# A change to a kernel

A Trainium2 kernel in raw Bass. Each change is traced through the code before it is run; then its result is given, and at the end why.

## The inputs

From the reference program:

~~~python
D_MODEL = 1024
BATCH = 1
SEQ = 256
DEPTH = 1
EPS = 1e-6
GRID_W = 64
D_MIX = D_MODEL
GLA_HEADS = 4
GLA_DK = 64
GLA_DV = 128
GLA_KEY_WIDTH = GLA_HEADS * GLA_DK
GLA_WIDTH = GLA_HEADS * GLA_DV
GLA_GATE_RANK = 16
GLA_GATE_NORM = 16.0
GLA_CHUNK = 64
ATT_HEADS = 8
ATT_KV_HEADS = 2
ATT_HEAD_DIM = 64
ATT_WIDTH = ATT_HEADS * ATT_HEAD_DIM
ATT_KV_WIDTH = ATT_KV_HEADS * ATT_HEAD_DIM
Q_BLOCK = 128
ROPE_THETA = 10000.0
N_GROUPS = 8
EXPERTS_PER_GROUP = 8
N_EXPERTS = N_GROUPS * EXPERTS_PER_GROUP
TOP_K = 2
D_EXPERT = 512
MOE_BLOCK = 128
IN_SIZES = (GLA_KEY_WIDTH, GLA_KEY_WIDTH, GLA_WIDTH, GLA_WIDTH,
            GLA_GATE_RANK, GLA_GATE_RANK,
            ATT_WIDTH, ATT_KV_WIDTH, ATT_KV_WIDTH)
D_IN = 2336
N_MEM = 256
NORM_EPS = 1e-6
NEG_INF = -1e30
MIX_WIDTH = D_MODEL
MOBA_WIDTH = MIX_WIDTH // 2
RET_WIDTH = MIX_WIDTH - MOBA_WIDTH
MOBA_HEAD_DIM = 64
MOBA_HEADS = MOBA_WIDTH // MOBA_HEAD_DIM
MOBA_BLOCK = 256
MOBA_TOPK = 3
MOBA_Q_BLOCK = 32
def setup_inputs(seed=0):
    out = dict(first_inputs(seed))
    for name, value in second_inputs(seed + 1).items():
        if name != "x":
            out[name + "_2"] = value
    return out
def setup_inputs(seed=0):
    import zlib
    import numpy as np
    out = dict(_drawn_inputs(seed))
    spreads = {}
    factors = {'gla_up_fwd_bias': 2.936,
     'gla_out_gain': 3.78,
     'q_norm_gain': 2.859,
     'k_norm_gain': 2.768,
     'b_group': 4.863,
     'b_expert': 5.897,
     'att_out_gain': 4.025,
     'norm2_gain': 2.816}
    for name, (base, spread) in spreads.items():
        noise = np.random.default_rng([zlib.crc32(name.encode()), seed]).standard_normal(out[name].shape)
        drawn = base * np.exp(spread * noise) if base else spread * noise
        out[name] = __import__('jax').numpy.asarray(drawn.astype(out[name].dtype))
    for name, factor in factors.items():
        out[name] = (out[name] * factor).astype(out[name].dtype)
    return out
~~~

## The kernel

This version passes the check below. Parts that the changes do not touch are left out, as marked.

~~~python
from contextlib import ExitStack
import numpy as np
import concourse.bass as bass
from concourse import mybir
F32 = mybir.dt.float32
I32 = mybir.dt.int32
ALU = mybir.AluOpType
ACT = mybir.ActivationFunctionType
AX = mybir.AxisListType
P = 128
SEQ, D = 256, 1024
TT = SEQ // P
# ... lines 13 to 16 left out
GQA_H, GQA_KV, HD = 8, 2, 64
# ... lines 18 to 27 left out
POST_RING = len(POST_SLOTS)
MOBA_H, RET_H, RET_DK, RET_DV = 8, 4, 64, 128
CROSS_H, CROSS_D = 4, 256
D_FF = 2816
KF = D_FF // P
# ... lines 33 to 39 stand in the diff
TOK = 32
BATCH = 4
NB = NE // BATCH
MAX_ROUNDS = SEQ // TOK
# ... lines 44 to 84 left out
    at, n = {}, 0
    for name, a in cols.items():
        at[name] = (n, n + a.shape[1])
# ... lines 88 to 111 left out
def build(nc, t_in, consts, out):
    c1_at, c2_at = consts["c1_at"], consts["c2_at"]
    with ExitStack() as ctx:
# ... lines 115 to 117 left out
        for signal, stages in (
                ("ss", "n1 mm att n2 fin pm om+pc oc+pf of"),
                ("rstd", "n1 mm gqa att n2 fin pm ret om+pc oc+pf of"),
                ("n", "mix mix2 pc pf"),
                ("tp", "n1 mm mix n2 pm mix2 pc pf"),
                ("Ta", "n1 mm mix n2 pm mix2 pc cmix pf"),
                ("Tv", "n1 mm mix n2 pm mix2 pc cmix pf")):
            base = 0
            for group in stages.split():
                names = group.split("+")
                for i, stage in enumerate(names):
                    counted[f"{stage}_{signal}"] = ("all_" + signal, base + i + 1 - len(names), len(names))
                base += (1 if group == "gqa" else TT) * len(names)
# ... lines 131 to 133 left out
        for signal, counts in (("mm", (10, 4, IN2_MM[6], 4, 9, 9)), ("ev0", (5, 2, IN2_EV[0][6], 2, 3, 3)),
                               ("ev1", (5, 2, IN2_EV[1][6], 2, 6, 6))):
            base = 0
            for stage, n in zip("in out in2 out2 cq co".split(), counts):
                if (stage, signal) != ("out", "ev0"):
                    counted[f"{stage}_{signal}"] = ("all_" + signal, base, 1)
                    base += n
        for signal in ("sc", "nm", "exp", "scaled", "ptp", "PT", "pv"):
            for stage, base in (("gqa", 0), ("moba", 8), ("cross", 14)):
# ... lines 143 to 149 stand in the diff
            counted[signal] = (name, base, 1)
        FIRST_QUARTERS = ("w1_first", "w1_second", "w1_third", "w1_in0")
        SUM_AT = {u: 4 * i for i, u in enumerate(IN2_SEVEN)}
        SUM_AT["cq"] = 4 * len(IN2_SEVEN)
        SUM_AT["co"] = SUM_AT["cq"] + 5
        counted["in2_T"], counted["down_T"] = ("down_T", 0, 1), ("down_T", SUM_AT["co"] + 5, 1)
        def in2_sum(u, part):
            return at("in2_T", SUM_AT[u] + 1 + ("t1", "t2", "b12", "t4", "rows").index(part))
        def cq_joined(part):
            return at("cq_ev1", 1 + ("u0", "P6", "P5", "P7", "P3", "P4").index(part))
        def co_joined(part):
            return at("co_ev1", 1 + ("P6", "P5", "P7", "P3", "u0", "P4").index(part))
# ... lines 162 to 170 left out
        def gs_at(stage, i):
            last = GU_SEVEN - 1
            if stage in ("p1", "silu11", "p7", "p5", "silu384"):
                return at("gs_act", 5 * i + 1 + ("p1", "silu11", "p7", "p5", "silu384").index(stage))
            if stage == "sums":
                return at("gs_dve", max(4 * i - 2, 1))
            return at("gs_dve", {"mult11": 4 * i + 3, "join": 4 * i + 4, "mult384": 4 * i + 5}[stage] - (i == last))
        for signal in ("moe_g", "moe_gu", "moe_d"):
            counted[signal] = (signal, 1, 1)
        def S(name):
            name = counted.get(name, (name,))[0]
            if name not in sems:
                sems[name] = ctx.enter_context(nc.semaphore(name))
            return sems[name]
        def at(name, value):
            _, base, stride = counted.get(name, (name, 0, 1))
            return S(name), base + stride * value
        ring = sb("ring", RING * SLOT)
        x = sb("x", TT * D).rearrange("p (t d) -> p t d", t=TT)
        xn = sb("xn", TT * D).rearrange("p (t d) -> p t d", t=TT)
# ... lines 191 to 194 left out
        big = sb("big", 6144)
        aux = sb("aux", 8192)
# ... lines 197 to 212 left out
        bank = [ctx.enter_context(nc.psum_tensor(f"bank{i}", [P, 512], F32)) for i in range(8)]
# ... lines 214 to 280 left out
        xn_flat = xn[:, :, :].rearrange("p t d -> p (t d)")
        c_kT = aux[:, 4096:6144].rearrange("p (k s) -> p k s", k=KD)
        c_v = aux[:, 0:2048].rearrange("p (t d) -> p t d", t=TT)
        mem = row_gain
        cv_weights = [aux[:, k * D:(k + 1) * D] for k in range(4)] + [xT_[:, 0:D], xT_[:, D:2 * D], mix_[:, 0:D], mix_[:, D:2 * D]]
        CV_COLS = CK_COLS = D // NB
        dead = c1_at["cum_f"][0]
        ck_weights = ([aux[:, 6144:7168], aux[:, 7168:8192], aux[:, 4096:5120], aux[:, 5120:6144], ck_rows[:, 0:D], ck_rows[:, D:2 * D],
                       row_gain[:, 0, :], c1[:, dead:dead + D]])
        moe_v = aux[:, 0:2 * D].rearrange("p (t d) -> p t d", t=TT)
        moe_k = aux[:, 6144:8192].rearrange("p (t d) -> p t d", t=TT)
# ... lines 292 to 294 left out
        mem_junk = aux[:, 1024:3072].rearrange("p (t d) -> p t d", t=TT)
# ... lines 296 to 300 left out
        in2_S = [aux[:, 2048 + 512 * m:2560 + 512 * m].rearrange("p (k s) -> p k s", k=4) for m in range(4)]
        in2_T = {1: [post_scratch[:, 1024 * m:1024 * (m + 1)] for m in range(3)]}
        in2_T[2] = in2_T[4] = [mix_[:, 0:1024], mix_[:, 1024:2048], c1[:, dead:dead + D]]
        in2_T[3] = in2_T[5] = [row_gain[:, 1, :], aux[:, 6144:7168], aux[:, 7168:8192]]
        in2_T["co"] = [big[:, 3072 + 1024 * m:3072 + 1024 * (m + 1)] for m in range(3)]
        in2_T["cq"] = [post_scratch[:, 1024 * m:1024 * (m + 1)] for m in range(1, 4)]
        SEVEN_UNIT = {"cq": 9, "co": 11}
# ... lines 308 to 316 left out
        probs2 = aux[:, 3072:3584].rearrange("p (i c) -> p i c", i=2)
        probsT2 = aux[:, 3584:4096].rearrange("p (i c) -> p i c", i=2)
        r_scores = post_scratch[:, 0:1536].rearrange("p (h c) -> p h c", h=RET_H)
        r_square = post_scratch[:, 2048:3072].rearrange("p (t c) -> p t c", t=TT)
        rope_tmp = xn_flat.rearrange("p (n t c) -> p n t c", n=4, t=TT)
        ret_o = xn_flat[:, 0:1024].rearrange("p (t c) -> p t c", t=TT)
        ret_g = xn_flat[:, 1024:2048].rearrange("p (t c) -> p t c", t=TT)
# ... lines 324 to 335 stand in the diff
        LAST_PARTS = [slice(512, 1024), slice(0, 256), slice(256, 512)]
        x_rows = t_in["x"][0].rearrange("(t p) d -> p t d", p=P)
        mem_rows = t_in["mem_2"][0].rearrange("(t p) d -> p t d", p=P)
        out_rows = out[0].rearrange("(t p) d -> p t d", p=P)
        def chunks(w):
            return w.rearrange("(k p) c -> p k c", p=P)
# ... lines 342 to 345 left out
        def cols_unit(w, c, signal, value):
            post.append((chunks(w)[:, :, c:c + 512], lambda s: s.rearrange("p (k c) -> p k c", k=KD), signal, value))
# ... lines 348 to 355 left out
        for u in range(N_GU):
            w = t_in["w_gate_up_2"][0]
            post.append(((chunks(w)[:, :, GU_COLS * u:GU_COLS * (u + 1)],
                          chunks(w)[:, :, D_FF + GU_COLS * u:D_FF + GU_COLS * (u + 1)]),
                         lambda s: s.rearrange("p (k w c) -> p k w c", k=KD, w=2),
                         *(("gu_mm", 2 * u + 2) if u < GU_FIRST else ("gs_mm", 7 * (u - GU_FIRST) + 7))))
        for n, kn in enumerate(DOWN_UNITS):
            post.append((chunks(t_in["w_down_2"][0])[:, 4 * n:4 * n + kn, :],
                         lambda s, m=kn: s[:, 0:m * D].rearrange("p (k c) -> p k c", k=m), "down_mm", n + 1))
        def in2_parts(u):
            w = post_slot(SEVEN_UNIT.get(u, u)).rearrange("p (j k n c) -> p j k n c", j=2, k=4, n=2)
            return ([w[:, j, :, n, :] for j in range(2) for n in range(2)],
                    [v.rearrange("p (k c) -> p k c", k=4) for v in in2_T[u]])
        def gate_up_parts(i):
            w = post_slot(12 + GU_FIRST + i).rearrange("p (j k w n c) -> p j k w n c", j=2, k=4, w=2, n=2)
            return ([w[:, j, :, :, n, :] for j in range(2) for n in range(2)],
                    [gs_T[i % 2][:, 1024 * m:1024 * (m + 1)].rearrange("p (k w c) -> p k w c", k=4, w=2) for m in range(3)])
        def gate_up_bank(i, m):
            return bank[(4 * (i + 1) + m) % 7][:, 0:SEQ]
        def gate_up_buffers(i):
            b = (xn_flat[:, 0:1536], aux[:, 6144:7680])[i % 2]
            return ([b[:, SEQ * m:SEQ * (m + 1)] for m in range(3)], b[:, 768:1536].rearrange("p (m w c) -> p m w c", m=3, w=2),
                    xn_flat[:, 1536 + P * (i % 2):1536 + P * (i % 2 + 1)])
        gs_T = [aux[:, 0:3072], aux[:, 3072:6144]]
        spare = c1[:, c1_at["cum_f"][0]:c1_at["cum_f"][0] + 1024]
        gs_S = [v.rearrange("p (k s) -> p k s", k=4) for v in (spare[:, 0:512], spare[:, 512:1024], row_gain[:, 1, 0:512], row_gain[:, 1, 512:1024])]
        gs_x = [[xT[:, 4 * j:4 * j + 4, t * P:(t + 1) * P] for j in range(2)] for t in range(TT)]
        def down_parts(n):
            h = DOWN_UNITS[n] // 2
            w = post_slot(G_DOWN + n)[:, 0:2 * h * D].rearrange("p (j k w c) -> p j k w c", j=2, k=h, w=2)
            sums = [down_T[n][:, 512 * h * i:512 * h * (i + 1)].rearrange("p (k c) -> p k c", k=h) for i in range(3)]
# ... lines 387 to 395 left out
        def post_wait(eng, u):
            eng.wait_ge(*at(f"w2_in{u % POST_RING}", 32 * (u // POST_RING + 1)))
        block = ctx.enter_context(nc.Block())
        @block.sync
        def _(sp):
            for t in range(TT):
                sp.dma_start(x[:, t, :], x_rows[:, t, :]).then_inc(S(f"x_in{t}"), 16)
            for g, (c, n) in enumerate(IN_UNITS):
                src = chunks(t_in["w_in"][0])[:, :, c:c + n]
                dst = slot(g)[:, 0:KD * n].rearrange("p (k c) -> p k c", k=KD)
                if g == 0:
                    for k, signal in enumerate(FIRST_QUARTERS):
                        sp.dma_start(dst[:, 2 * k:2 * k + 2, :], src[:, 2 * k:2 * k + 2, :]).then_inc(S(signal), 16)
# ... lines 409 to 431 left out
            def resident(dst, k, n, c, signal):
                sp.dma_start(dst.rearrange("p (k c) -> p k c", k=n), rows[:, k:k + n, c:c + D]).then_inc(S(signal), 16)
# ... lines 434 to 500 left out
        def _(pool):
# ... lines 502 to 517 left out
            def rstd(name, n, width, col, ready):
                pool.wait_ge(*at(f"{name}_ss", ready))
                pool.tensor_scalar(stat[:, col:col + n], stat[:, col:col + n], 1.0 / width, EPS, ALU.mult,
                                   ALU.add).then_inc(S("pool_chain"), 1)
# ... lines 522 to 580 left out
                rstd_tile("pf", t, 54)
            rstd_tile("of", 0, 56)
            pool.wait_ge(*at("last_ss", 2))
            pool.tensor_tensor(stat[:, 117:118], stat[:, 114:115], stat[:, 115:116], ALU.add).then_inc(S("pool_chain"), 1)
            pool.wait_ge(*at("pool_chain", pool_chain[0] + 1))
            pool.tensor_scalar(stat[:, 117:118], stat[:, 117:118], 1.0, EPS, ALU.mult, ALU.add).then_inc(S("pool_chain"), 1)
            pool.wait_ge(*at("pool_chain", pool_chain[0] + 2))
            pool.wait_ge(*at("last_ss", 3))
            pool.tensor_tensor(stat[:, 116:117], stat[:, 116:117], stat[:, 117:118], ALU.add).then_inc(S("pool_chain"), 1)
# ... lines 590 to 592 left out
        def _(pe):
            def transposes(name, src, t, b0=None):
                if b0 is None:
                    pe.wait_ge(*at(f"{name}_n", t + 1))
                    b0 = 4 + 2 * t
                for k in range(KD):
                    i = pe.transpose(bank[b0 + k // 4][:, (k % 4) * P:(k % 4 + 1) * P],
                                     src[:, t, k * P:(k + 1) * P], ident)
                i.then_inc(S(f"{name}_tp"), 1)
# ... lines 602 to 604 left out
            def wait_T(name, t):
                pe.wait_ge(*at(f"{name}_Ta", t + 1))
                pe.wait_ge(*at(f"{name}_Tv", t + 1))
# ... lines 608 to 965 left out
            with pe.Fori(0, rounds) as c, pe.Fori(0, NB) as b:
# ... lines 967 to 970 left out
                def hidden(part, q, dst, signal):
                    arrive(part, q)
                    w = slot(PRE_UNITS + MOE_UNITS.index((part, q))).rearrange("p (k c) -> p k c", k=KD)
                    for k in range(KD):
                        if (part, q, k) == ("gate", 0, 4):
                            pe.wait_ge(*at("moe_xg_v", it + 1))
                        for j in range(4):
                            i = pe.matmul(dst[TOK * j:TOK * (j + 1), 0:P], xg[:, k, TOK * q:TOK * (q + 1)],
                                          w[:, k, j * P:(j + 1) * P], start=(k == 0), stop=(k == KD - 1),
                                          tile_position=(0, TOK * j))
                    i.then_inc(S(signal), 1)
# ... lines 982 to 1041 left out
            def post_linear(name, T, lhsT, u, g):
                post_wait(pe, g)
                linear(name, T, lhsT, u, unit_of(g))
            def out_linear(name, T, g, next_T):
                for t in range(TT):
                    wait_T(T, t)
                    for u in range(2):
                        if t == 0:
                            post_wait(pe, g + u)
# ... lines 1051 to 1055 left out
            def in2_seven(u):
                (b11, b12, b21, b22), (t1, t2, t4) = in2_parts(u)
                s1, s2, s3, s4 = in2_S
                x00, x01, _, x11 = [gs_x[t][j] for t in range(TT) for j in range(2)]
                def block_product(b, left, right, first=True):
                    for k in range(4):
                        i = pe.matmul(in2_bank[u][b][:, 0:SEQ], left[:, k, :], right[:, k, :], start=(first and k == 0),
                                      stop=(k == 3), skip_group_check=not first)
                        if k == 3:
                            i.then_inc(S("in2_mm"), 1)
                        if k % 2 == 1:
                            yield
# ... lines 1068 to 1074 left out
                pe.wait_ge(*in2_sum(u, "t2"))
# ... lines 1076 to 1083 left out
                pe.wait_ge(*in2_sum(u, "b12"))
# ... lines 1085 to 1090 left out
                pe.wait_ge(*in2_sum(u, "t4"))
                yield from block_product(3, x11, t4, False)
            def in2_products():
                for u in range(6):
                    post_wait(pe, u)
# ... lines 1096 to 1228 left out
            post_wait(pe, 6)
# ... lines 1230 to 1242 left out
            post_wait(pe, 7)
# ... lines 1244 to 1255 left out
            def cq_products():
                (b11, b12, b21, b22), (t1, t2, t4) = in2_parts("cq")
                s1, s2, s3, s4 = in2_S
                x00, x01, _, x11 = [gs_x[t][j] for t in range(TT) for j in range(2)]
                def block_product(b, w, rows, first=True):
                    for m in range(2):
                        for k in range(4):
                            i = pe.matmul(bank[b][:, m * P:(m + 1) * P], w[:, k, m * P:(m + 1) * P], rows[:, k, :],
                                          start=(first and m == 0 and k == 0), stop=(k == 3), skip_group_check=True)
                    i.then_inc(S("cq_mm"), 1)
                wait_T("pc", 0)
                post_wait(pe, 8)
                linear_T("cq", 8, xT, 0, slice(0, P), None, out2_gone)
                post_wait(pe, 9)
                out2_gone(2)
                block_product(2, b11, x00)
                transposes("pc", xn, 1)
                pe.wait_ge(*at("cq_ev0", 1))
                block_product(2, b21, x01, False)
# ... lines 1275 to 1278 left out
                block_product(3, t2, s2)
                block_product(4, t1, s1)
                block_product(5, b12, s3)
                pe.wait_ge(*cq_joined("P5"))
                block_product(4, b22, s4, False)
                pe.wait_ge(*cq_joined("P7"))
                block_product(5, t4, x11, False)
            cq_products()
            pe.wait_ge(*at("ck_ev", 4))
# ... lines 1288 to 1294 stand in the diff
                        i = pe.matmul(bank[b][:, 0:SEQ], left[:, k, :], right[:, k, :], start=(first and k == 0),
                                      stop=(k == 3), skip_group_check=not first)
                    i.then_inc(S("co_mm"), 1)
                wait_T("cmix", 0)
                post_wait(pe, 11)
                block_product(3, x00, b11)
                post_wait(pe, 10)
                product("co", xT, 0, 0, unit_of(10))
                pe.wait_ge(*at("co_ev0", 1))
                block_product(3, x01, b21, False)
                wait_T("cmix", 1)
                pe.wait_ge(*in2_sum("co", "rows"))
                block_product(1, s2, t2)
                block_product(6, s1, t1)
                block_product(7, s3, b12)
                pe.wait_ge(*co_joined("P5"))
                block_product(6, s4, b22, False)
                product("co", xT, 0, 1, unit_of(10))
                transposes("pf", xn, 0)
                pe.wait_ge(*co_joined("P7"))
                block_product(7, x11, t4, False)
            co_products()
            def hidden(j, lo, hi):
                w = post_slot(12 + j // 2).rearrange("p (k w c) -> p k w c", k=KD, w=2)
                for gu in range(2):
                    for k in range(KD):
                        i = pe.matmul(bank[j % 4][:, gu * SEQ + lo:gu * SEQ + hi],
                                      w[:, k, gu, (j % 2) * P:(j % 2 + 1) * P],
# ... lines 1323 to 1345 stand in the diff
            def gate_up_products(i):
                (b11, b12, b21, b22), (t1, t2, t4) = gate_up_parts(i)
                s1, s2, s3, s4 = gs_S
                def block_product(m, left, right, first):
                    for k in range(4):
                        j = pe.matmul(gate_up_bank(i, m), left[:, k, :], right[:, k, :, :], start=(first and k == 0), stop=(k == 3),
                                      skip_group_check=not first)
                    j.then_inc(S("gs_mm"), 1)
                post_wait(pe, 12 + GU_FIRST + i)
# ... lines 1355 to 1375 stand in the diff
                w, (t1, t2, t4), (s1, s2, s3, s4), a = down_parts(n)
                left, right = {"P1": (a[0][0], w[:, 0, :, 0, :]), "P2": (a[0][1], w[:, 1, :, 0, :]), "P3": (s4, w[:, 1, :, 1, :]),
                               "P4": (a[1][1], t4), "P5": (s1, t1), "P6": (s2, t2), "P7": (s3, w[:, 0, :, 1, :])}[name]
                h = DOWN_UNITS[n] // 2
                for b, c in (P4_PARTS[lo:hi] if name == "P4" else [(DOWN_BANK[name], slice(0, 512))]):
# ... lines 1381 to 1384 left out
            for n in range(4):
                post_wait(pe, G_DOWN + n)
                pe.wait_ge(*at("ff_h", 4 * n + 4))
                pe.wait_ge(*at("down_T", n + 1))
                for name in DOWN_ORDER:
                    if (n, name) == (0, "P1"):
                        pe.wait_ge(*gs_at("join", GU_SEVEN - 2))
                    if (n, name) == (0, "P5"):
                        gate_up_turn(GU_SEVEN - 1)
                    if (n, name) == (0, "P4"):
                        pe.wait_ge(*at("ff_h", KF))
                    i = down_product(n, name)
                i.then_inc(S("down_mm"), 1)
            for n in (4, 5):
                post_wait(pe, G_DOWN + n)
                pe.wait_ge(*at("down_T", n + 1))
            for name in DOWN_ORDER[:-1]:
                down_product(4, name)
                down_product(5, name).then_inc(S("down_fin"), 1)
            for part in range(2):
                down_product(4, "P4", part, part + 1)
                down_product(5, "P4", part, part + 1).then_inc(S("down_fin"), 1)
        @block.scalar
        def _(act):
            A = nc.scalar.activation
            act_chain = [0]
            def link(i):
                i.then_inc(S("act_chain"), 1)
                act_chain[0] += 1
                act.wait_ge(*at("act_chain", act_chain[0]))
# ... lines 1415 to 1421 left out
            def evac_T(name, gain=None, dst=xT, tiles=range(TT), b0=(4, 6)):
                for t in tiles:
                    act.wait_ge(*at(f"{name}_tp", t + 1))
                    src = bank[b0[t]]
                    if gain is None:
                        i = A(dst[:, 0:4, t * P:(t + 1) * P], src[:, :].rearrange("p (k s) -> p k s", k=4), ACT.Copy)
                    else:
                        for k in range(4):
                            i = A(dst[:, k, t * P:(t + 1) * P], src[:, k * P:(k + 1) * P], ACT.Copy,
                                  scale=col_gain[:, gain, k:k + 1])
                    i.then_inc(S(f"{name}_Ta"), 1)
# ... lines 1433 to 1525 left out
            def silu_gate(t):
                act.wait_ge(*at(f"in_ev{t}", 5))
                A(gla_sg[:, t, :], proj[:, t, C_GG:C_GG + 512], ACT.Silu).then_inc(S("gg_silu"), 1)
# ... lines 1529 to 1557 left out
            with act.Fori(0, rounds) as c, act.Fori(0, NB) as b:
# ... lines 1559 to 1561 left out
                for q in range(BATCH):
# ... lines 1563 to 1571 left out
                    A(eg[:, q % 2, :], bank[q % 2][:, 0:P], ACT.Silu).then_inc(S("moe_e"), 1)
# ... lines 1573 to 1646 left out
            def gate(t):
                in2_ready(act, t, 5)
                A(ret_g[:, t, :], proj2[:, t, C_RG:C_RG + 512], ACT.Silu).then_inc(S("rg_silu"), 1)
# ... lines 1650 to 1665 left out
            def y_square(name, of, col, t):
                if name == "co":
                    act.wait_ge(*co_joined("P4" if t else "P3"))
                    act.wait_ge(*at("co_ev0", 3))
                else:
                    act.wait_ge(*at(f"{name}_ev{t}", 2))
                square(of, y, col, xn, t)
            def co_evac():
                act.wait_ge(*at("co_mm", 1))
                A(y[:, 0, 768:1024], bank[3][:, 0:SEQ], ACT.Copy)
                A(y[:, 1, 512:768], bank[3][:, 0:SEQ], ACT.Copy).then_inc(S("co_ev0"), 1)
                act.wait_ge(*at("co_mm", 2))
                A(y[:, 0, 0:512], bank[2][:, :], ACT.Copy).then_inc(S("co_ev0"), 1)
                act.wait_ge(*at("co_mm", 3))
                A(y[:, 0, 512:768], bank[3][:, 0:SEQ], ACT.Copy).then_inc(S("co_ev0"), 1)
            def y_and_next(name, of, col, nx, next_col, gain):
                if name == "co":
# ... lines 1683 to 1685 left out
                for t in range(TT):
                    y_square(name, of, col, t)
                    act.wait_ge(*at(f"{of}_x", t + 1))
                    square(nx, x, next_col, mix, t)
                    if (name, t) == ("out2", 1):
# ... lines 1691 to 1697 stand in the diff
                return c_qT[:, 4 + 2 * n:6 + 2 * n, t * P:(t + 1) * P]
            y_and_next("out2", "om", 48, "pc", 50, 3)
            act.wait_ge(*at("cq_mm", 2))
            A(cq_block(0, 0), bank_pair(2), ACT.Copy, scale=CROSS_D ** -0.5).then_inc(S("cq_ev0"), 1)
# ... lines 1702 to 1707 left out
            for n in range(TT * CROSS_H):
                act.wait_ge(*at("cross_nm", n + 1))
                if n >= 2:
                    act.wait_ge(*at("cross_ptp", n - 1))
                A(probs2[:, n % 2, :], bank[2 + n % 2][:, 0:SEQ], ACT.Exp, bias=negmax[:, n:n + 1],
                  accum_out=esum[:, n:n + 1]).then_inc(S("cross_exp"), 1)
                if n == 6:
# ... lines 1715 to 1723 stand in the diff
                A(quads[:, :, 0, :], quads[:, :, 0, :], ACT.Silu).then_inc(S("gs_act"), 1)
            def gate_up_turned(i):
# ... lines 1726 to 1738 stand in the diff
                A(e11, gate_up_bank(i, 0)[:, 0:P], ACT.Silu).then_inc(S("gs_act"), 1)
                act.wait_ge(*at("gs_mm", 7 * i + 4))
                A(p7, gate_up_bank(i, 2), ACT.Copy).then_inc(S("gs_act"), 1)
                if i >= 1:
                    gate_up_turned(i - 1)
                act.wait_ge(*at("gs_mm", 7 * i + 5))
# ... lines 1745 to 1747 left out
            act.wait_ge(*at("down_fin", 1))
            A(down_p1, DOWN_BANK["P1"][:, :], ACT.Copy).then_inc(S("down_p1"), 1)
            y_square("down", "of", 56, 0)
            for n, c in enumerate(LAST_PARTS):
                act.wait_ge(*at("down_ev1", n + 1))
                A(xn[:, 1, c], y[:, 1, c], ACT.Square, scale=D ** -0.5, accum_out=stat[:, 114 + n:115 + n]).then_inc(S("last_ss"), 1)
        @block.vector
        def _(dve):
            V = nc.vector
            dve_chain = [0]
            V.memset(xn[:, 0, 0:P], 0.0).then_inc(S("clock_in"), 1)
            def link(i):
                i.then_inc(S("dve_chain"), 1)
                dve_chain[0] += 1
                dve.wait_ge(*at("dve_chain", dve_chain[0]))
            def scaled(name, src, col, gain=None, dst=xn, signal=None, tiles=range(TT)):
                for t in tiles:
                    dve.wait_ge(*at(f"{name}_rstd", t + 1))
                    r = stat[:, col + t:col + t + 1]
                    if gain is None:
                        i = V.tensor_scalar(dst[:, t, :], src[:, t, :], r, None, ALU.mult)
                    else:
                        i = V.scalar_tensor_tensor(dst[:, t, :], src[:, t, :], r, gain, ALU.mult, ALU.mult)
                    i.then_inc(S(signal or f"{name}_n"), 1)
            def evac_T(name, gain=None, dst=xT, tiles=range(TT), b0=(4, 6)):
                for t in tiles:
                    dve.wait_ge(*at(f"{name}_tp", t + 1))
                    src = bank[b0[t] + 1]
                    if gain is None:
                        i = V.tensor_copy(dst[:, 4:8, t * P:(t + 1) * P], src[:, :].rearrange("p (k s) -> p k s", k=4))
                    else:
                        i = V.tensor_tensor(dst[:, 4:8, t * P:(t + 1) * P], src[:, :].rearrange("p (k s) -> p k s", k=4),
                                            col_gain[:, gain, 4:8].unsqueeze(2).to_broadcast([P, 4, P]), ALU.mult)
                    i.then_inc(S(f"{name}_Tv"), 1)
# ... lines 1782 to 1812 left out
            for a, b, g in ((0, GQA_H, 0), (GQA_H, NH, HD)):
                gain = qk_gain[:, g:g + HD].unsqueeze(1).unsqueeze(1).to_broadcast([P, TT, b - a, HD])
                i = V.tensor_tensor(qk[:, :, a:b, :], qk[:, :, a:b, :], gain, ALU.mult)
            link(i)
            for t in range(TT):
                dve.wait_ge(*at("gate_ln", t + 1))
                V.scalar_tensor_tensor(la[:, t, :], bank[6 + t][:, :], 0.0, gate_tmp[:, 0, t, :], ALU.min,
                                       ALU.subtract).then_inc(S("la"), 1)
# ... lines 1821 to 1889 left out
            def att_fold_squares(t):
# ... lines 1891 to 1893 left out
                V.tensor_tensor(q[:, 0, :], q[:, 0, :], q[:, 1, :], ALU.add).then_inc(S("att_folded"), 1)
# ... lines 1895 to 1901 left out
            def gla_squares_sum(t):
                dve.wait_ge(*at("gla_sq", 2 * (t + 1)))
                V.tensor_reduce(stat[:, 8 + 4 * t:12 + 4 * t], gate_tmp[:, 1, t, :].rearrange("p (h d) -> p h d", h=GLA_H),
                                AX.X, ALU.add).then_inc(S("gla_ss"), 1)
# ... lines 1906 to 2024 left out
            V.tensor_tensor(rg[0], lg, over(rs[0], NG), ALU.subtract).then_inc(S("route_d"), 1)
# ... lines 2026 to 2038 left out
            V.tensor_tensor(r8[2], r8[0], over(rs[1], EPG), ALU.subtract).then_inc(S("route_d"), 1)
# ... lines 2040 to 2060 left out
            with dve.Fori(0, rounds) as c:
                with dve.Fori(0, NB) as b:
# ... lines 2063 to 2093 left out
                    for n in range(4):
# ... lines 2095 to 2097 left out
                        V.tensor_tensor(xs, xs, bank[n][:, :], ALU.add).then_inc(S("moe_xadd"), 1)
                V.memset(first_round, 0.0)
                V.tensor_scalar(slots_now, slots_now, float(TOK), None, ALU.add).then_inc(S("moe_round"), 1)
# ... lines 2101 to 2114 left out
            evac_T("pm", 1)
            scaled("fin", x, 6, row_gain[:, 1, :], x, "x_final")
            def in2_sums(u, *parts):
                (b11, b12, b21, b22), (t1, t2, t4) = in2_parts(u)
                for part in parts:
                    if part == "t1":
                        post_wait(dve, SEVEN_UNIT.get(u, u))
                        V.tensor_tensor(t1, b12, b11, ALU.subtract).then_inc(S("in2_T"), 1)
                    elif part == "t2":
                        dve.wait_ge(*in2_sum(u, "t1"))
                        V.tensor_tensor(t2, b22, t1, ALU.subtract).then_inc(S("in2_T"), 1)
                    elif part == "b12":
                        V.tensor_tensor(b12, b22, b12, ALU.subtract).then_inc(S("in2_T"), 1)
                    else:
                        dve.wait_ge(*in2_sum(u, "t2"))
                        V.tensor_tensor(t4, b21, t2, ALU.subtract).then_inc(S("in2_T"), 1)
            def in2_seven(u, part):
                c, r = IN2_UNITS[u], [in2_scale[:, t:t + 1] for t in range(TT)]
                c12, c21, c22 = proj2[:, 0, c + SEQ:c + 2 * SEQ], proj2[:, 1, c:c + SEQ], proj2[:, 1, c + SEQ:c + 2 * SEQ]
                def joined(dst, b, s, a):
                    return V.scalar_tensor_tensor(dst, in2_bank[u][b][:, 0:SEQ], s, a, ALU.mult, ALU.add)
# ... lines 2136 to 2140 left out
                elif part == "P5":
# ... lines 2142 to 2144 left out
                elif part == "P7":
                    dve.wait_ge(*at("in2_mm", IN2_MM[u] + 5))
                    dve.wait_ge(*at("in2_ev1", IN2_EV[1][u] + 2))
                    joined(c22, 3, r[1], c22).then_inc(S("in2_ev1"), 1)
                elif part == "P3":
                    dve.wait_ge(*at("in2_mm", IN2_MM[u] + 6))
                    joined(c12, 2, r[0], c12).then_inc(S("in2_ev1"), 1)
# ... lines 2152 to 2162 stand in the diff
                return V.tensor_tensor(s4, gs_x[0][1], s2, ALU.subtract)
            row_sums("pm")
            in2_sums(1, "t1", "t2", "b12", "t4")
            def in2_evac(u):
# ... lines 2167 to 2172 left out
            def rope(c0, nh, hw, name, between=None):
# ... lines 2174 to 2183 left out
                link(V.tensor_tensor(lo, tmp[0], tmp[1], ALU.subtract))
                V.tensor_tensor(hi, tmp[2], tmp[3], ALU.add).then_inc(S("rope"), 1)
            def moba_max(n):
# ... lines 2187 to 2192 left out
                link(V.tensor_tensor(p, bank[2 + n % 2][:, :].rearrange("p (j s) -> p j s", s=w),
                                     C2("causal", 2 * P - w, 2 * P).unsqueeze(1).to_broadcast([P, len(heads), w]), ALU.add))
# ... lines 2195 to 2298 left out
            for t in range(TT):
                dve.wait_ge(*at("ret_sq", t + 1))
                V.tensor_reduce(stat[:, 40 + RET_H * t:40 + RET_H * (t + 1)],
                                r_square[:, t, :].rearrange("p (h d) -> p h d", h=RET_H), AX.X, ALU.add).then_inc(S("ret_ss"), 1)
# ... lines 2303 to 2318 left out
            def gained(ev, row, t):
                if ev == "co":
                    dve.wait_ge(*at("co_ev0", 3))
                    dve.wait_ge(*co_joined("P4" if t else "P3"))
# ... lines 2323 to 2326 left out
            def add_normed(of, col, signal, t, parts=1):
                dve.wait_ge(*at(f"{of}_rstd", t + 1))
                for n in range(parts):
                    c = slice(n * D // parts, (n + 1) * D // parts)
                    V.scalar_tensor_tensor(x[:, t, c], y_gained[:, c], stat[:, col + t:col + t + 1], x[:, t, c],
                                           ALU.mult, ALU.add).then_inc(S(signal), 1)
            c12, c21, c22 = y[:, 0, 768:1024], y[:, 1, 512:768], y[:, 1, 768:1024]
            def co_join(part):
                def joined(dst, b, a):
                    return V.tensor_tensor(dst, a, bank[b][:, 0:SEQ], ALU.add)
                if part == "P6":
                    dve.wait_ge(*at("co_mm", 4))
                    dve.wait_ge(*at("co_ev0", 1))
                    joined(c12, 1, c12)
                    joined(c21, 1, c21).then_inc(S("co_ev1"), 1)
                elif part == "P5":
                    dve.wait_ge(*at("co_mm", 5))
                    dve.wait_ge(*co_joined("P6"))
                    joined(c22, 6, c21).then_inc(S("co_ev1"), 1)
                elif part == "P7":
                    dve.wait_ge(*at("co_mm", 6))
                    dve.wait_ge(*co_joined("P5"))
# ... lines 2349 to 2372 left out
            row_sums("pc").then_inc(S("in2_T"), 1)
# ... lines 2374 to 2376 left out
            def cq_join(part):
# ... lines 2378 to 2386 left out
                elif part == "P5":
# ... lines 2388 to 2390 left out
                elif part == "P7":
# ... lines 2392 to 2394 left out
                elif part == "P3":
# ... lines 2396 to 2412 left out
            for n in range(units + lag):
# ... lines 2414 to 2421 left out
                if n >= lag:
                    m = n - lag
                    dve.wait_ge(*at("cross_ptp", m + 1))
                    if m >= 2:
# ... lines 2426 to 2432 stand in the diff
                _, _, (s1, s2, s3, s4), a = down_parts(n)
                dve.wait_ge(*at("ff_h", 4 * n + DOWN_UNITS[n]))
                V.tensor_tensor(s3, a[0][0], a[1][0], ALU.subtract)
                link(V.tensor_tensor(s1, a[1][0], a[1][1], ALU.add))
                link(V.tensor_tensor(s2, s1, a[0][0], ALU.subtract))
                V.tensor_tensor(s4, a[0][1], s2, ALU.subtract)
            def down_sums(n):
                w, (t1, t2, t4), _, _ = down_parts(n)
                post_wait(dve, G_DOWN + n)
                if n < 2:
                    dve.wait_ge(*at("gs_mm", 7 * (GU_SEVEN - 1 + n)))
                elif n < 5:
                    dve.wait_ge(*at("down_mm", n - 1))
                b11, b12, b21, b22 = w[:, 0, :, 0, :], w[:, 0, :, 1, :], w[:, 1, :, 0, :], w[:, 1, :, 1, :]
                link(V.tensor_tensor(t1, b12, b11, ALU.subtract))
# ... lines 2448 to 2480 stand in the diff
                V.tensor_tensor(quads[:, :, 0, :], quads[:, :, 0, :], quads[:, :, 1, :], ALU.mult).then_inc(S("gs_dve"), 1)
            for i in range(GU_SEVEN):
                (p1, p7, p5), quads, e11 = gate_up_buffers(i)
                c12, c21, c22 = (quads[:, m, :, :].rearrange("p w c -> p (w c)") for m in range(3))
                more = i + 1 < GU_SEVEN
                if more:
                    gate_up_sums(i + 1, 0)
                if i >= 1:
# ... lines 2489 to 2495 stand in the diff
                    gate_up_sums(i + 1, 2)
                    gate_up_sums(i + 1, 3)
                else:
                    down_sums(0)
                dve.wait_ge(*gs_at("silu11", i))
                V.tensor_tensor(e11, e11, gate_up_bank(i, 0)[:, P:2 * P], ALU.mult).then_inc(S("gs_dve"), 1)
                dve.wait_ge(*gs_at("p7", i))
# ... lines 2503 to 2510 stand in the diff
                V.tensor_tensor(c12, p1, gate_up_bank(i, 3), ALU.add).then_inc(S("gs_dve"), 1)
            gate_up_gate(GU_SEVEN - 1)
            down_sums(1)
            for n in (4, 5):
                down_rows(n)
            for n in range(2, len(DOWN_UNITS)):
                down_sums(n)
            def down_join(dst, a, b, ready, signal=None):
                dve.wait_ge(*at("down_fin", ready))
                i = V.tensor_tensor(dst, a, b, ALU.add)
                if signal:
                    i.then_inc(S(signal), 1)
                else:
                    link(i)
            p = {name: b[:, :] for name, b in DOWN_BANK.items()}
# ... lines 2526 to 2565 left out
~~~

## The check

Each version is built for the chip and then run in the instruction-level simulator with its race detector on. The run must end, and the outputs must be finite and agree with the reference within bounds. A version can fail by a data race, a semaphore race, a deadlock, NaN or inf, wrong values, a read of memory that it has not written, or a refusal by the build. The simulator fills memory that was never written with NaN and refuses most reads of bytes that still belong to an earlier tile. The race detector takes semaphore waits and drains, with what follows from them, as order. Queue order serves between TensorE's matmuls and transposes, except in the row-tile case below; on another engine it does not order a compute instruction's write after an earlier compute instruction's read, whatever the distance. It also counts as data races, when nothing orders them, two engines on one PSUM bank and 32-partition quadrant, reads included; two matmuls from different row tiles of one tiling mode into one bank and quadrant; and two Pool instructions in which different Q7 cores both read or both write the same 16 partitions, the cores being counted from each operand's start partition. A wait on an engine's compute instruction covers its earlier compute instructions. Most reads of SBUF or PSUM bytes last written under another tensor's name are refused, padding included.

## Change 1, to the kernel above

~~~diff
--- before.py
+++ after.py
@@ -33,7 +33,7 @@
 GU_COLS = 256
 N_GU = D_FF // GU_COLS
 G_DOWN = 12 + N_GU
-GU_FIRST = 2
+GU_FIRST = 1
 GU_SEVEN = N_GU - GU_FIRST
 DOWN_UNITS = [4, 4, 4, 4, 4, 2]
 RING, SLOT = 6, 4096
@@ -143,7 +143,7 @@
                 counted[f"{stage}_{signal}"] = ("attention_" + signal, base, 1)
         for signal, name in (("gs_mm", "sc"), ("gs_tp", "ptp"), ("gs_act", "exp"), ("gs_dve", "PT")):
             counted[signal] = ("attention_" + name, 22, 1)
-        for signal, base in (("gu_mm", 0), ("down_mm", 4), ("down_fin", 8)):
+        for signal, base in (("gu_mm", 0), ("down_mm", 2 * GU_FIRST), ("down_fin", 2 * GU_FIRST + 4)):
             counted[signal] = ("ffn_mm", base, 1)
         for signal, name, base in (("w1_second", "late_in0", 0), ("w1_third", "late_in1", 0),
                                    ("w2_in3", "late_in0", 16), ("w2_in4", "late_in1", 16)):
@@ -324,12 +324,13 @@
         y = mix
         c_qT = big[:, 0:2048].rearrange("p (k s) -> p k s", k=KD)
         ffT = big[:, 0:KF * SEQ].rearrange("p (k s) -> p k s", k=KF)
-        down_T = 2 * [aux[:, 3072:6144], aux[:, 0:3072]] + [aux[:, 3072:6144], aux[:, 6144:7680]]
+        down_T = 2 * [aux[:, 0:3072], aux[:, 3072:6144]] + [aux[:, 0:3072], aux[:, 6144:7680]]
         down_S = [post_scratch[:, 1024 * n:1024 * (n + 1)] for n in range(4)] + [c2[:, 0:1024], c2[:, 1024:1536]]
         down_p1 = c2[:, 1536:2048]
         down_V, down_Q, down_R = row_gain[:, 1, 0:512], row_gain[:, 1, 512:1024], big[:, 5632:6144]
         y_gained = post_scratch[:, 0:D]
-        ff_e = xn_flat[:, 0:1024].rearrange("p (i c) -> p i c", i=4)
+        ff_e = big[:, 5632:6144].rearrange("p (i c) -> p i c", i=2)
+        co_S = [big[:, 512 * m:512 * (m + 1)].rearrange("p (k s) -> p k s", k=4) for m in range(4)]
         DOWN_ORDER = ("P1", "P2", "P6", "P5", "P3", "P7", "P4")
         DOWN_BANK = {name: bank[b] for name, b in zip(DOWN_ORDER, (5, 6, 0, 1, 2, 3, 4))}
         P4_PARTS = [(DOWN_BANK["P4"], slice(0, 256)), (bank[7], slice(256, 512))]
@@ -1288,7 +1289,7 @@
             cross_attention(2)
             def co_products():
                 (b11, b12, b21, b22), (t1, t2, t4) = in2_parts("co")
-                s1, s2, s3, s4 = in2_S
+                s1, s2, s3, s4 = co_S
                 x00, x01, _, x11 = [gs_x[t][j] for t in range(TT) for j in range(2)]
                 def block_product(b, left, right, first=True):
                     for k in range(4):
@@ -1323,23 +1324,12 @@
                                       xT[:, k, lo:hi], start=(k == 0), stop=(k == KD - 1))
                 if hi == SEQ:
                     i.then_inc(S("gu_mm"), 1)
-            wait_T("pf", 0)
-            for j in range(4):
-                if j % 2 == 0:
-                    post_wait(pe, 12 + j // 2)
-                pe.wait_ge(*(co_joined("u0") if j < 2 else at("co_ev0", j)))
-                hidden(j, 0, P)
-                if j == 1:
-                    transposes("pf", xn, 1)
-            wait_T("pf", 1)
-            for j in range(4):
-                hidden(j, P, SEQ)
             def gate_up_turn(i):
                 _, quads, e11 = gate_up_buffers(i)
                 pe.wait_ge(*gs_at("mult384", i))
                 pe.wait_ge(*gs_at("mult11", i))
                 if i >= 1:
-                    pe.wait_ge(*at("ff_h", 4 + 2 * i))
+                    pe.wait_ge(*at("ff_h", 2 * GU_FIRST + 2 * i))
                 for m, h in enumerate((e11, quads[:, 1, 0, :], quads[:, 0, 0, :], quads[:, 2, 0, :])):
                     k = pe.transpose(bank[7][:, m * P:(m + 1) * P], h, ident)
                 k.then_inc(S("gs_tp"), 1)
@@ -1355,21 +1345,33 @@
                 if i >= 2:
                     pe.wait_ge(*gs_at("join", i - 2))
                 block_product(0, gs_x[0][0], b11, True)
+                if i == 0:
+                    transposes("pf", xn, 1)
+                    pe.wait_ge(*gs_at("p1", 0))
+                    block_product(0, gs_x[0][1], b21, False)
+                    wait_T("pf", 1)
+                    for j in range(2 * GU_FIRST):
+                        hidden(j, P, SEQ)
                 pe.wait_ge(*gs_at("sums", i))
                 block_product(1, s2, t2, True)
-                pe.wait_ge(*gs_at("p1", i))
-                block_product(0, gs_x[0][1], b21, False)
                 if i >= 1:
+                    pe.wait_ge(*gs_at("p1", i))
+                    block_product(0, gs_x[0][1], b21, False)
                     gate_up_turn(i - 1)
                 block_product(2, s3, b12, True)
                 if i >= 1:
                     pe.wait_ge(*gs_at("mult11", i - 1))
-                pe.wait_ge(*at("ff_h", 4))
+                pe.wait_ge(*at("ff_h", 2 * GU_FIRST))
                 block_product(3, s1, t1, True)
                 pe.wait_ge(*gs_at("p7", i))
                 block_product(2, gs_x[1][1], t4, False)
                 pe.wait_ge(*gs_at("p5", i))
                 block_product(3, s4, b22, False)
+            wait_T("pf", 0)
+            post_wait(pe, 12)
+            pe.wait_ge(*co_joined("u0"))
+            for j in range(2 * GU_FIRST):
+                hidden(j, 0, P)
             for i in range(GU_SEVEN):
                 gate_up_products(i)
             def down_product(n, name, lo=0, hi=2):
@@ -1691,7 +1693,8 @@
                         act.wait_ge(*at("cq_mm", 1))
                         A(cq_block(0, 1), bank_pair(2), ACT.Copy, scale=CROSS_D ** -0.5)
                         A(cq_block(1, 0), bank_pair(2), ACT.Copy, scale=CROSS_D ** -0.5).then_inc(S("cq_ev0"), 1)
-                    evac_T(nx, gain, tiles=(t,))
+                    if (name, t) != ("co", 1):
+                        evac_T(nx, gain, tiles=(t,))
             def bank_pair(b):
                 return bank[b][:, 0:SEQ].rearrange("p (m s) -> p m s", m=2)
             def cq_block(t, n):
@@ -1715,9 +1718,6 @@
                     cross_evac(0)
             cross_evac(1)
             y_and_next("co", "oc", 52, "pf", 54, 4)
-            for j in range(4):
-                act.wait_ge(*at("gu_mm", j + 1))
-                A(ff_e[:, j % 4, :], bank[j % 4][:, 0:SEQ], ACT.Silu).then_inc(S("ff_silu"), 1)
             def gate_up_rest(i):
                 quads = gate_up_buffers(i)[1]
                 act.wait_ge(*gs_at("join", i))
@@ -1726,13 +1726,17 @@
                 j = 2 * (GU_FIRST + i)
                 act.wait_ge(*at("gs_tp", i + 1))
                 A(ffT[:, j:j + 2, :].rearrange("p k s -> p (k s)"), bank[7][:, :], ACT.Copy).then_inc(S("ff_h"), 2)
-            act.wait_ge(*at("ff_h", 4))
             for i in range(GU_SEVEN):
                 (p1, p7, p5), _, e11 = gate_up_buffers(i)
                 if i >= 1:
                     gate_up_rest(i - 1)
                 act.wait_ge(*at("gs_mm", 7 * i + 1))
                 A(p1, gate_up_bank(i, 0), ACT.Copy).then_inc(S("gs_act"), 1)
+                if i == 0:
+                    evac_T("pf", 4, tiles=(1,))
+                    for j in range(2 * GU_FIRST):
+                        act.wait_ge(*at("gu_mm", j + 1))
+                        A(ff_e[:, j, :], bank[j][:, 0:SEQ], ACT.Silu).then_inc(S("ff_silu"), 1)
                 act.wait_ge(*at("gs_mm", 7 * i + 3))
                 if i >= 2:
                     act.wait_ge(*at("gs_tp", i - 1))
@@ -2152,11 +2156,11 @@
                 else:
                     dve.wait_ge(*at("in2_mm", IN2_MM[u] + 7))
                     joined(c21, 3, r[1], c21).then_inc(S("in2_ev1"), 1)
-            def row_sums(name):
+            def row_sums(name, sums=in2_S):
                 for t in range(TT):
                     dve.wait_ge(*at(f"{name}_Ta", t + 1))
                     dve.wait_ge(*at(f"{name}_Tv", t + 1))
-                s1, s2, s3, s4 = in2_S
+                s1, s2, s3, s4 = sums
                 V.tensor_tensor(s3, gs_x[0][0], gs_x[1][0], ALU.subtract)
                 link(V.tensor_tensor(s1, gs_x[1][0], gs_x[1][1], ALU.add))
                 link(V.tensor_tensor(s2, s1, gs_x[0][0], ALU.subtract))
@@ -2426,7 +2430,24 @@
                         dve.wait_ge(*at("cross_pv", m - 1))
                     V.tensor_copy(probsT2[:, m % 2, :], bank[6 + m % 2][:, 0:SEQ]).then_inc(S("cross_PT"), 1)
             cross_evac(1)
-            row_sums("cmix").then_inc(S("in2_T"), 1)
+            row_sums("cmix", co_S).then_inc(S("in2_T"), 1)
+            def gate_up_sums(i, part):
+                (b11, b12, b21, b22), (t1, t2, t4) = gate_up_parts(i)
+                if part == 0:
+                    post_wait(dve, 12 + GU_FIRST + i)
+                    if i >= 2:
+                        dve.wait_ge(*at("gs_mm", 7 * i - 7))
+                    link(V.tensor_tensor(t1, b12, b11, ALU.subtract))
+                elif part == 1:
+                    link(V.tensor_tensor(t2, b22, t1, ALU.subtract))
+                elif part == 2:
+                    V.tensor_tensor(b12, b22, b12, ALU.subtract)
+                elif i == 0:
+                    link(V.tensor_tensor(t4, b21, t2, ALU.subtract))
+                else:
+                    V.tensor_tensor(t4, b21, t2, ALU.subtract).then_inc(S("gs_dve"), 1)
+            for part in range(4):
+                gate_up_sums(0, part)
             dve.wait_ge(*at("postcross_in", 16))
             y_and_next("co", "oc", 52, 1, "pf", 54, 4)
             def down_rows(n):
@@ -2448,33 +2469,10 @@
                 link(V.tensor_tensor(t2, b22, t1, ALU.subtract))
                 V.tensor_tensor(b12, b22, b12, ALU.subtract)
                 V.tensor_tensor(t4, b21, t2, ALU.subtract).then_inc(S("down_T"), 1)
-            def gate_up_sums(i, part):
-                (b11, b12, b21, b22), (t1, t2, t4) = gate_up_parts(i)
-                if part == 0:
-                    post_wait(dve, 12 + GU_FIRST + i)
-                    if i >= 2:
-                        dve.wait_ge(*at("gs_mm", 7 * i - 7))
-                    link(V.tensor_tensor(t1, b12, b11, ALU.subtract))
-                elif part == 1:
-                    link(V.tensor_tensor(t2, b22, t1, ALU.subtract))
-                elif part == 2:
-                    V.tensor_tensor(b12, b22, b12, ALU.subtract)
-                else:
-                    V.tensor_tensor(t4, b21, t2, ALU.subtract).then_inc(S("gs_dve"), 1)
-            for t in range(TT):
-                dve.wait_ge(*at("pf_Ta", t + 1))
-                dve.wait_ge(*at("pf_Tv", t + 1))
-            s1, s2, s3, s4 = gs_S
-            V.tensor_tensor(s3, gs_x[0][0], gs_x[1][0], ALU.subtract)
-            link(V.tensor_tensor(s1, gs_x[1][0], gs_x[1][1], ALU.add))
-            link(V.tensor_tensor(s2, s1, gs_x[0][0], ALU.subtract))
-            V.tensor_tensor(s4, gs_x[0][1], s2, ALU.subtract)
-            for part in range(4):
-                gate_up_sums(0, part)
-            for j in range(4):
+            row_sums("pf", gs_S).then_inc(S("gs_dve"), 1)
+            for j in range(2 * GU_FIRST):
                 dve.wait_ge(*at("ff_silu", j + 1))
-                V.tensor_tensor(ffT[:, j, :], ff_e[:, j % 4, :], bank[j % 4][:, SEQ:2 * SEQ], ALU.mult).then_inc(S("ff_h"), 1)
-            down_rows(0)
+                V.tensor_tensor(ffT[:, j, :], ff_e[:, j, :], bank[j][:, SEQ:2 * SEQ], ALU.mult).then_inc(S("ff_h"), 1)
             def gate_up_gate(i):
                 quads = gate_up_buffers(i)[1]
                 dve.wait_ge(*gs_at("silu384", i))
@@ -2489,7 +2487,7 @@
                     gate_up_gate(i - 1)
                 if more:
                     gate_up_sums(i + 1, 1)
-                dve.wait_ge(*at("gs_mm", 7 * i + 2))
+                dve.wait_ge(*at("gs_mm", 7 * i + (2 if i else 3)))
                 dve.wait_ge(*gs_at("p1", i))
                 link(V.tensor_tensor(p1, p1, gate_up_bank(i, 1), ALU.add))
                 if more:
@@ -2503,8 +2501,8 @@
                 link(V.tensor_tensor(p7, p7, p1, ALU.add))
                 dve.wait_ge(*gs_at("p5", i))
                 V.tensor_tensor(c22, p7, p5, ALU.add)
-                if i % 2 == 1 and i >= 3:
-                    down_rows((i - 1) // 2)
+                if i % 2 == 0 and i >= 2:
+                    down_rows(i // 2 - 1)
                 dve.wait_ge(*at("gs_mm", 7 * i + 6))
                 V.tensor_tensor(c21, p1, gate_up_bank(i, 2), ALU.add)
                 dve.wait_ge(*at("gs_mm", 7 * i + 7))
~~~

### Trace

1. The hunks, in order.
 - `GU_FIRST` goes from 2 to 1. With `N_GU` = 2816/256 = 11, `GU_SEVEN` becomes 10 (was 9) and `G_DOWN` stays 23.
 - The bases of `down_mm` and `down_fin` on `ffn_mm` become 2 and 6.
 - `down_T` halves swap; `ff_e` moves to `big[5632:6144]`; new `co_S` at `big[0:2048]`.
 - PE: co products read `co_S`; the plain `hidden` loop covers j = 0, 1; `transposes("pf", xn, 1)` moves inside unit i=0; P2 precedes P6 at i=0; `ff_h` waits use `2 * GU_FIRST`.
 - ACT: pf tile 1 evacuation and `ff_silu` move after p1(0); the wait on `ff_h` 4 goes.
 - DVE: `row_sums` takes a destination; `gate_up_sums(0)` runs before co's norm; row sums of pf signal `gs_dve`; i=0 waits `gs_mm` 3; `down_rows` moves to even i.

2. Counts. `gu_mm` is raised twice, `down_mm` four times (n = 0..3), so bases 0, 2, 6 fit. `gs_dve`: pf row sums 1, sums(1) 2, mult11(0) 3, join(0) 4, mult384(0) 5, sums(2) 6. `gs_at` gives 1, 2, 3, 4, 5, 6. At the end: sums(9) 34, mult11(8) 35, join(8) 36, mult384(8) 37, mult11(9) 38, join(9) 39, mult384(9) 40. `gs_at` with `- (i == last)` gives 38, 39 and 40. These agree.

3. Does `co_S` overwrite live `c_qT`? `row_sums("cmix", co_S)` first waits for both `cmix_Ta` and `cmix_Tv` of both tiles. Those evacuate the attention output, which PE makes after the score products that read `c_qT`. PE finishes matmuls in program order. The body of `cross_evac` is left out, but the waits on both halves cover it. Later `ffT[:, 0:2, :]` overwrites `co_S` s1 only after `gu_mm`, which PE raises after the co products. Closed.

4. Does early `gate_up_sums(0)` write live bytes? It writes `gs_T[0]` = `aux[0:3072]`, over `c_v` (0:2048) and the old s1, s2 (2048:3072). `c_v` is read by the same attention products that precede `cmix_T*`, and s1, s2 of co now live in `big`. Its load, post unit 13, goes to a slot whose former unit is at most 8, since `w2_in4` shows at least five slots; that unit does not wait for co. Closed.

5. Is `ff_e` safe? It lies on co's t4, `big[5120:6144]`. ACT writes it after `gu_mm`, following PE's `block_product(7, x11, t4, False)`. `ffT` ends at 22*256 = 5632. Two rows of 256 fill the new view. Closed.

6. Does unit i=0 close a cycle? PE does P1 (`gs_mm` 1, bank 4), transposes pf 1 into banks 6 and 7, then waits p1(0). ACT takes p1 on `gs_mm` 1, then evacuates tile 1. DVE evacuates the other half in the left-out part of `y_and_next`. PE then runs P2 (`gs_mm` 2) and the second hidden halves; ACT makes `ff_silu`; DVE sums the rows and raises `gs_dve` 1; PE runs P6 (`gs_mm` 3). DVE's `(2 if i else 3)` matches that. ACT's wait on 3 for silu11 covers P2. No cycle. p1 lands in `xn_flat[0:256]`, tile 0, whose transposition PE finished earlier.

7. `ff_h`: DVE raises it to 2; `gate_up_turned(i)` raises it to 4+2i. The removed ACT wait: ACT's first increment follows `gs_tp` 1, which follows mult384(0) on DVE, behind DVE's two increments. `down_rows(0)` at i=2 needs 4 (turned(0), in ACT's trip 1); `down_rows(3)` at i=8 needs 16 (turned(6), trip 7); `down_rows(4)` needs 20 and `down_rows(5)` 22 (turned(9)). Closed.

8. The `down_T` swap. The last unit i=9 uses `gs_T[1]`. `down_sums(0)` writes `aux[0:3072]` after `gs_mm` 7*9 = 63, when i=8 is finished; `down_sums(1)` waits 70. `down_sums(5)` writes `aux[6144:7680]`, now the buffers of i=9, but `down_sums(2)` has already waited for `down_mm` 1, raised after PE transposed those buffers. Closed.

9. The PSUM banks depend on i too, and the last i moved from 8 to 9. `gate_up_bank(i, m)` is `bank[(4 * (i + 1) + m) % 7]`. For i=8: 1, 2, 3, 4. For i=9: 40 % 7 = 5, so 5, 6, 0, 1. `DOWN_BANK` is unchanged: P1 in 5, P2 in 6, P6 in 0, P5 in 1. With the old last unit i=8 the first three down products avoided its banks 1 to 4, and waiting for join(7) freed banks 4, 5, 6, 0. Now P1, P2 and P6 meet three banks of the unit in progress. Which waits guard them?

10. PE for down unit 0 waits for `post_wait(23)`, `ff_h` 4, `down_T` 1, and before P1 `gs_at("join", GU_SEVEN - 2)` = join(8) = 36. The wait that would cover i=9, mult11(9) and mult384(9) in `gate_up_turn(GU_SEVEN - 1)`, comes only before P5. DVE at i=9 runs the p1 addition (bank 6), then `down_sums(0)`, then waits silu11 and runs `V.tensor_tensor(e11, e11, gate_up_bank(i, 0)[:, P:2 * P], ALU.mult)`, which reads bank 5. `down_T` 1 comes before that read, so it does not cover it.

11. Could another wait cover it? In `gate_up_products(9)` PE waits p1(9), mult11(8), p7(9) and p5(9). These cover ACT's reads of bank 5, since silu11 precedes p5 on ACT, but not DVE's mult11(9). The tail of ACT's p5 is left out; its count follows p1, silu11 and p7 of its unit, and the printed ACT lines before it hold no wait on mult11(i). Lines 1381 to 1384, the inner part of the down product, are left out; the printed waits reach only 36, while mult11(9) is 38. So P1, writing bank 5 over all 128 partitions, is unordered with DVE's read of it.

12. Bank 0 likewise: P6 writes it before `gate_up_turn(9)`, while DVE's `c21` addition reads `gate_up_bank(9, 2)` = bank 0 after `gs_mm` 69, beyond `down_T` 1. Bank 6 is covered by `down_T` 1, because the p1 addition is linked before `down_sums(0)`. The Trainium skill's PSUM page says that engines meeting on one bank and quadrant raise a collision error and must be ordered by bank with semaphores; bytes aside, these are also the same columns.

13. Weighing. Counts, SBUF reuse and the moved first unit all close. One fault stands: with ten seven-product units the last uses banks 5, 6, 0, 1, and down P1 and P6 reuse 5 and 0 behind a wait for join(8) only. The missing order does not depend on timing, so the race detector should report TensorE's write against VectorE's read of bank 5 before any output is compared. The forecast is a data race.

Verdict before the run: it fails with a data race (chance of passing: 5 in 100).

### Result

The version failed with a data race.

~~~text
PsumBankConflict: PSUM bank conflict (core 0): PE WRITE(bank5) and the earlier DVE READ(bank5) both use PSUM bank 5, partitions 0-31, and nothing orders them: the earlier instruction is DVE instruction #956 and engine PE is only synchronized with DVE instructions through #955.
Prior Instruction I-4826 : DVE TensorTensor wait:S[attention_exp]>=69 out=[dt.float32@xn_set+1664:[[2048, 128], [1, 128]]] in=[dt.float32@xn_set+1664:[[2048, 128], [1, 128]], dt.float32@bank5_set+128:[[512, 128], [1, 128]]] op=AluOpType.mult  update:S[attention_PT]++1
Current Instruction I-2898 :  PE Matmult wait:S[attention_PT]>=58 out=[dt.float32@bank5_set:[[512, 128], [1, 512]]] in=[dt.float32@ring_set+20480:[[24576, 128], [1, 512]], dt.float32@big_set:[[6144, 128], [1, 128]]] start_tensor_calc=True stop_tensor_calc=False tile_size=(128, 128) tile_position=(0, 0) 
~~~

## Trying a fix

Steps 9 to 12 found it: DVE's read at exp 69 is mult11(9) on bank5; PE's write behind PT 58 is down P1. P6 on bank 0 shares the fault. Early products need banks that join(8) frees: 2, 3 and 4, so `DOWN_BANK` must rotate.

~~~diff
--- before.py
+++ after.py
@@ -333,5 +333,5 @@
         co_S = [big[:, 512 * m:512 * (m + 1)].rearrange("p (k s) -> p k s", k=4) for m in range(4)]
         DOWN_ORDER = ("P1", "P2", "P6", "P5", "P3", "P7", "P4")
-        DOWN_BANK = {name: bank[b] for name, b in zip(DOWN_ORDER, (5, 6, 0, 1, 2, 3, 4))}
+        DOWN_BANK = {name: bank[b] for name, b in zip(DOWN_ORDER, (2, 3, 4, 5, 6, 0, 1))}
         P4_PARTS = [(DOWN_BANK["P4"], slice(0, 256)), (bank[7], slice(256, 512))]
         LAST_PARTS = [slice(512, 1024), slice(0, 256), slice(256, 512)]
~~~

P1, P2 and P6 now write banks 2, 3 and 4, whose reads by unit 8 precede join(8). P5, P3, P7 and P4 take 5, 6, 0 and 1 after `gate_up_turn(9)`, whose mult384(9) wait covers unit 9's readers. Counts stay as they were. The risk is a bank number written out in the left-out closing lines, or a later fault that the stop hid; printed readers go through `DOWN_BANK`, so a pass is likely. Chance of passing: 88 in 100.

The patched version passed the check.

The pass shows that the rotated banks clear the reported race; the patched version was not run on a chip. The patch cures the fault, adds no wait and gives nothing up. "`DOWN_BANK` must rotate" is false: waits for mult11(9) before P1 and for join(9) before P6 would serve too. That ACT's P5 copies end before join(8) and mult384(9) rests on left-out lines.

## Why change 1 failed

Two engines that meet on one PSUM bank and 32-partition quadrant need an order between them, whichever bytes they touch; the check and the Trainium skill's PSUM page both say so. Before the change the last unit used banks 1 to 4, so P1, P2 and P6 kept off them. A run on a chip can be harmed: collision error 1004, or P1 overwriting columns 128 to 255 before the read. That is not run.

The trace in hindsight. Steps 9 to 12 decided it. One detail of step 11 is false: the printed waits reach 37, not 36, because `gate_up_turn(8)` inside `gate_up_products(9)` waits for mult384(8) = 37, which its list of waits omits. That is still short of 38, so the conclusion stands. Step 13's "a wait for join(8) only" has the same slip.

Step 4 had only a lower bound on the slot count ("at least five slots"), inferred from the name `w2_in4`. Steps 3, 6 and 11 leaned partly on left-out lines. The pass of the patched version, which changes only `DOWN_BANK`, settles the doubts of steps 3, 4 and 6 for the simulator.

Step 12's second fault, P6 in bank 0 against the `c21` addition, follows from the same lines but was not reported. The patched version lacks it: P6 uses bank 4, and P7 reaches bank 0 only after the wait for 40.

To carry over. When a change alters the number of units whose PSUM banks rotate with the index, recompute the last unit's banks and check, for each bank the next phase uses, that its waits cover the last access by another engine.
